# A change to a kernel

A Trainium2 kernel in raw Bass. Each change is traced through the code before it is run; then its result is given, and at the end why.

## The inputs

From the reference program:

~~~python
D_MODEL = 1024
BATCH = 1
SEQ = 256
DEPTH = 2
CHUNK = 64
Q_BLOCK = 128
N_GROUPS = 4
GROUP_WIDTH = D_MODEL // N_GROUPS
D_MIX = N_GROUPS * GROUP_WIDTH
HEAD_DIM = 64
N_HEADS_G = GROUP_WIDTH // HEAD_DIM
DIFF_D = HEAD_DIM // 2
Q_LORA = 256
KV_LORA = 128
QK_NOPE = 64
QK_ROPE = 32
V_HEAD = HEAD_DIM
ROPE_THETA = 10000.0
IDX_HEADS = 8
IDX_DIM = 32
TOPK_MAX = 256
BAND_CHUNKS = 8
REL_CLIP = 128
D_FF = 2816
N_EXPERTS = 8
TOP_K = 2
D_FF_EXPERT = 3584
N_DENSE = (DEPTH + 1) // 2
N_MOE = DEPTH // 2
EPS = 1e-6
IN_LAYOUT = (
    ('a_q', N_HEADS_G * 2 * DIFF_D), ('a_k', N_HEADS_G * 2 * DIFF_D), ('a_v', N_HEADS_G * 2 * DIFF_D),
    ('b_qd', Q_LORA), ('b_kvd', KV_LORA), ('b_kr', QK_ROPE),
    ('c_q', GROUP_WIDTH), ('c_k', GROUP_WIDTH), ('c_v', GROUP_WIDTH),
    ('c_qi', IDX_HEADS * IDX_DIM), ('c_ki', IDX_DIM), ('c_wi', IDX_HEADS),
    ('d_q', GROUP_WIDTH), ('d_k', GROUP_WIDTH), ('d_v', GROUP_WIDTH),
)
DEPTH_2 = 1
N_HEADS_NA = 8
GRID_W = 64
def setup_inputs(seed=0):
    out = dict(first_inputs(seed))
    for name, value in second_inputs(seed + 1).items():
        if name != "x":
            out[name + "_2"] = value
    return out
def setup_inputs(seed=0):
    import zlib
    import numpy as np
    out = dict(_drawn_inputs(seed))
    spreads = {}
    factors = {'mla_q_norm_g': 8.0, 'band_rel_bias': 2.978, 'ffn2_post_g_2': 3.524}
    for name, (base, spread) in spreads.items():
        noise = np.random.default_rng([zlib.crc32(name.encode()), seed]).standard_normal(out[name].shape)
        drawn = base * np.exp(spread * noise) if base else spread * noise
        out[name] = jnp.asarray(drawn.astype(out[name].dtype))
    for name, factor in factors.items():
        out[name] = (out[name] * factor).astype(out[name].dtype)
    return out
~~~

## The kernel

This version passes the check below. Parts that the changes do not touch are left out, as marked.

~~~python
import math
from contextlib import ExitStack
import concourse.bass as bass
import numpy as np
from concourse import mybir
F32 = mybir.dt.float32
F32R = mybir.dt.float32r
BF16 = mybir.dt.bfloat16
I32 = mybir.dt.int32
ALU = mybir.AluOpType
ACT = mybir.ActivationFunctionType
AX_X = mybir.AxisListType.X
P = 128
# ... lines 14 to 126 left out
def program(nc, d):
    with ExitStack() as ctx:
# ... lines 129 to 154 left out
        unit = sb("unit", [P, 2 * P])
        ident, ones = unit[:, 0:P], unit[:, P:2 * P]
# ... lines 157 to 163 left out
        rstd = sb("rstd", [P, 8])
        nmax = sb("nmax", [P, 2, 4])
        rden = sb("rden", [P, 3, 4])
        lamc = sb("lamc", [P, 8])
        w16 = sb("w16", [P, NB, 8])
        top8 = sb("top8", [P, 8])
        minus_half = sb("minus_half", [P, 8])
        flag = sb("flag", [1, 1], I32)
        ps = ctx.enter_context(nc.psum_tensor("ps", [P, 8, 512], F32))
        QK = {"A": arena[:, 0:1024], "B": arena[:, 0:2048], "latent": arena[:, 1024:1792], "C": arena[:, 2048:3584],
              "D": xt_words[:, 2304:3328], "N0": arena[:, 0:1024], "N1": arena[:, 1024:2048], "L0": arena[:, 2048:3072],
              "L1": arena[:, 3072:4096]}
        PR = arena[:, 4096:6144].rearrange("p (u s k) -> p u s k", u=2, s=4)
        UQ = arena[:, 6144:6912].rearrange("p (k n) -> p k n", k=2)
        UKV = arena[:, 6912:7424]
        PT = arena[:, 7424:8448].rearrange("p (h b q) -> p h b q", h=4, b=NB)
        proj_words = arena[:, N_WORK:]
        PROJ = proj_words.rearrange("p (b n) -> p b n", b=NB)
        XT = proj_words[:, 0:KT * T].rearrange("p (k n) -> p k n", k=KT)
        YB = proj_words[:, 0:NB * D].rearrange("p (b n) -> p b n", b=NB)
        XG = proj_words[:, XG_AT:XG_AT + D].rearrange("p (k s) -> p k s", k=KT)
        YE = proj_words[:, YE_AT:YE_AT + D]
        PSEL = proj_words[:, PS_AT:PS_AT + T].rearrange("p (b s) -> p b s", b=NB)
        CT = proj_words[:, CT_AT:CT_AT + T].rearrange("p (b s) -> p b s", b=NB)
        ada_acc = Z[:, 0:6 * D].rearrange("p (m n) -> p m n", m=6)
        ada_ring = Z[:, 6 * D:Z_WORDS].rearrange("p (s n) -> p s n", s=ADA_RING)
        final_g, f1_post_g = alibi[:, 0:D], band[:, 0:D]
        ada_places = [(proj_words if in_proj else arena)[:, word:word + CHW] for in_proj, word in ADA_AHEAD]
        na_bias = Z[:, NA_AT:NA_AT + 4096].rearrange("p (b g h k) -> p b g h k", b=2, g=2, h=4)
        dil_bias = Z[:, DIL_AT:DIL_AT + 4096].rearrange("p (b g h k) -> p b g h k", b=2, g=2, h=4)
        lnm = Z[:, LNM_AT:LNM_AT + 512].rearrange("p (b k) -> p b k", b=2)
        tri = Z[:, TRI_AT:TRI_AT + P]
        iota = Z[:, IOTA_AT:IOTA_AT + P]
        router = Z[:, RW_AT:RW_AT + 64].rearrange("p (k e) -> p k e", k=KT)
        def rt(i, n):
            return Z[:, RT_AT + i:RT_AT + i + n]
        r_logit = rt(0, 32).rearrange("p (b n) -> p b n", b=NB)
        r_marked = rt(32, 32).rearrange("p (b n) -> p b n", b=NB)
        r_top = rt(64, 16).rearrange("p (b n) -> p b n", b=NB)
        r_take = rt(80, 16).rearrange("p (b n) -> p b n", b=NB)
        r_sel = rt(96, 16).rearrange("p (b n) -> p b n", b=NB)
        r_exp = rt(112, 16).rearrange("p (b n) -> p b n", b=NB)
        r_comb = rt(128, 16).rearrange("p (b n) -> p b n", b=NB)
        r_rank = rt(176, 18).rearrange("p (b n) -> p b n", b=NB)
        r_nv1 = rt(160, 2)
        r_e2 = rt(162, 2)
        r_den = rt(164, 2)
        r_cnt = rt(166, 1)
        r_rk = rt(168, 2)
        r_cb = rt(170, 2)
        sgt = FS[:, 0:512].rearrange("p (b n) -> p b n", b=2)
        XGH = [XTH[:, a:a + 4, :].rearrange("p a (c s) -> p (a c) s", c=2) for a in (0, 4)]
        XGL = [XTL[:, a:a + 4, :].rearrange("p a (c s) -> p (a c) s", c=2) for a in (0, 4)]
        hbuf = FS[:, 512:1024].rearrange("p (b n) -> p b n", b=2)
        KB = xt_words[:, 0:768].rearrange("p (b h n) -> p b h n", b=2, h=4)
        squared = xt_words[:, 768:1024].rearrange("p (h e) -> p h e", h=4)
        den = xt_words[:, 4032:4088].rearrange("p (n h) -> p n h", h=4)
        root_diag = xt_words[:, 3840:4096].rearrange("p (b q) -> p b q", b=NB)
        wide_diag = proj_words[:, 4096:4608].rearrange("p (i b q) -> p i b q", i=2, b=NB)
        hT2H = XTH[:, 0:NB, :].rearrange("p b (f q) -> p b f q", f=2)
        hT2L = XTL[:, 0:NB, :].rearrange("p b (f q) -> p b f q", f=2)
        spare = [xt_words[:, at:at + D] for at in (0, D)]
        KIREP = xt_words[:, 1280:1536].rearrange("p (b n) -> p b n", b=NB)
        picks = [xt_words[:, 1536:1792].rearrange("p (i k) -> p i k", i=2),
                 xt_words[:, 1792:2304].rearrange("p (i k) -> p i k", i=2)]
        KI4 = FS[:, 0:1024].rearrange("p (h n) -> p h n", h=4)
        SEL = [FS[:, 1280:1408], FS[:, 1024:1280]]
        TR = xt_words[:, 1024:1280].rearrange("p (i h n) -> p i h n", i=4, h=4)
        junk = FS[:, 1280:1536]
# ... lines 233 to 239 stand in the diff
        ada_ahead = [sem(f"ada_ahead{i}") for i in range(len(ADA_AHEAD))]
        full_o = [sem(f"ring_full_overflow{i}") for i in range(RING)]
        lo_ready_o = sem("lo_ready_overflow")
        ada_full = [sem(f"ada_full{i}") for i in range(ADA_RING)]
        ada_half, ada_used = sem("ada_half"), sem("ada_used")
        cols_in, gates_in = sem("cols_in"), sem("gates_in")
        x_in, const_in, route_in, late_in, layer_in, rows_in, rows_in2 = (
            sem(n) for n in ("x_in", "const_in", "route_in", "late_in", "layer_in", "rows_in", "rows_in2"))
        out_done = sem("out_done")
        zero_ready, csilu_ready, lam_exp_in, lam_exp_out = (sem(n) for n in ("zero_ready", "csilu_ready", "lam_exp_in", "lam_exp_out"))
        mod_ps, mod_ready, mod_cols = sem("mod_ps"), sem("mod_ready"), sem("mod_cols")
        sq_ready, turnable, xt_ps, xt_ready = (sem(n) for n in ("sq_ready", "turnable", "xt_ps", "xt_ready"))
        gemm_out = sem("gemm_out")
        silu_ready, h_ready, hT_ps, hT_ready = (sem(n) for n in ("silu_ready", "h_ready", "hT_ps", "hT_ready"))
        y_part = sem("y_part")
        res_sq, x_ready = sem("res_sq"), sem("x_ready")
        fill_ps, filled = sem("fill_ps"), sem("filled")
        ki_cleared = sem("ki_cleared")
        b_sq, b_normed, b_roped, c_ready = (sem(n) for n in ("b_sq", "b_normed", "b_roped", "c_ready"))
        scores, biased, probs, combined, idx_added = (sem(n) for n in ("scores", "biased", "probs", "combined", "idx_added"))
        pT_ps, pT_ready, o_ps, mixed = (sem(n) for n in ("pT_ps", "pT_ready", "o_ps", "mixed"))
        route_ps, route_max, route_exp, route_sel, rank_ps, route_ready = (
            sem(n) for n in ("route_ps", "route_max", "route_exp", "route_sel", "rank_ps", "route_ready"))
        dve_chain, root_in, root_out, half_ready = (sem(n) for n in ("dve_chain", "root_in", "root_out", "half_ready"))
        moe_sems = []
        for sweep, tag in enumerate(("", "_overflow")):
            m = {n: sem("moe_" + n + tag) for n in (
                "sel_copied", "psel", "ct_ready", "xg_ps", "xg_full", "xg_hi", "xg_ready", "silu_ready",
                "h_ready", "hT_ps", "hT_hi", "hT_ready", "ct_ps", "ye_ready", "sc_ps", "sc_added",
                "x_done", "xg_done", "sq_done", "gated")}
            if sweep == 0:
                m.update(full=full, hi_ready=hi_ready, lo_ready=lo_ready, piece_done=piece_done,
                         first=piece_no(MOE_CHUNK), freed=piece_no(MOE_CHUNK))
            else:
                m.update(full=full_o, lo_ready=lo_ready_o, hi_ready=sem("hi_ready_overflow"),
                         piece_done=sem("piece_done_overflow"), first=0, freed=SPLITS)
            m["sweep"] = sweep
            moe_sems.append(m)
        stream, ada = d["stream"], d["ada"]
        def chunk_loaded(eng, m, local, turn):
            before = (MOE_CHUNK if m["sweep"] == 0 else 0) + local
            eng.wait_ge(m["full"][(MOE_CHUNK + local) % RING], turn * 16 + 16 * (before // RING + 1))
        def expert_piece(local, half):
            return (ring[:, (MOE_CHUNK + local) % RING, half * PIECE:(half + 1) * PIECE],
                    piece_no(MOE_CHUNK + local, half) % SPLITS)
        block = ctx.enter_context(nc.Block())
        @block.sync
        def _(sp):
            sp.dma_start(X[:, :, :], d["x"].rearrange("a (b p) n -> p (a b) n", p=P)).then_inc(x_in, 16)
            def load_chunks(first, count):
                def load(n, turn, s):
                    sp.wait_ge(lo_ready, turn * (2 * RING) + piece_no(n - RING, 2))
                    src = stream[bass.ds(turn * RING + n, 1)].rearrange("a p n -> (a p) n")
                    sp.dma_start(ring[:, n % RING, :], src).then_inc(full[n % RING], 16)
                stream_turns(sp, count, 1, first, load)
            for n in range(RING):
                if n in (0, 2):
                    sp.wait_ge(ada_ahead[2 if n == 0 else -1], 16)
                sp.dma_start(ring[:, n, :], stream[n]).then_inc(full[n], 16)
            load_chunks(RING, FFN1_CHUNK - RING)
            sp.wait_ge(route_ready, 1)
            over = sp.value_load(flag[0:1, 0:1], min_val=0, max_val=1)
            with sp.If(over > 0):
                sp.wait_ge(lo_ready, piece_no(FFN1_CHUNK))
                s0 = MOE_CHUNK % RING
                for n in range(RING):
                    sp.dma_start(ring[:, (s0 + n) % RING, :], stream[MOE_CHUNK + n]).then_inc(full_o[(s0 + n) % RING], 16)
                with sp.Fori(1, EXPERTS * EX_CHUNKS // RING) as turn:
                    for n in range(RING):
                        sp.wait_ge(lo_ready_o, turn * (2 * RING) + 2 * (n - RING + 1))
                        src = stream[bass.ds(turn * RING + (MOE_CHUNK + n), 1)].rearrange("a p n -> (a p) n")
                        sp.dma_start(ring[:, (s0 + n) % RING, :], src).then_inc(full_o[(s0 + n) % RING], 16)
                sp.wait_ge(lo_ready_o, 2 * EX_TOTAL)
            load_chunks(FFN1_CHUNK, N_CHUNKS - FFN1_CHUNK)
            out = d["out"].rearrange("a (b p) n -> p (a b) n", p=P)
            for b in range(NB):
                sp.wait_ge(x_ready, OUT_ROWS + 1 + b)
                sp.dma_start(out[:, b, :], X[:, b, :]).then_inc(out_done, 16)
            sp.wait_ge(out_done, 16 * NB)
        @block.gpsimd
        def _(pool):
            def load_ada(a, turn=0):
                before = a - ADA_RING if a >= ADA_EARLY + ADA_RING else a - ADA_EARLY
                pool.wait_ge(ada_used, turn * ADA_RING + (before + 1))
                src = ada[bass.ds(turn * ADA_RING + a, 1)].rearrange("a p n -> (a p) n")
                pool.dma_start(ada_ring[:, a % ADA_RING, :], src).then_inc(ada_full[a % ADA_RING], 16)
            def load_adas(first, count):
                with pool.Fori(0, count // ADA_RING) as turn:
                    for a in range(first, first + ADA_RING):
                        load_ada(a, turn)
            roots = [0]
            def root(lo, hi):
                roots[0] += 1
                pool.wait_ge(root_in, roots[0])
                pool.tensor_tensor(rstd[:, lo:hi], rstd[:, lo:hi], minus_half[:, lo:hi], ALU.pow).then_inc(root_out, 1)
            def rows_roots(lo=0):
                for b in range(NB):
                    root(lo + b, lo + b + 1)
            for a in range(ADA_RING):
                pool.dma_start(ada_ring[:, a, :], ada[a]).then_inc(ada_full[a], 16)
            for i, dst in enumerate(ada_places):
                pool.dma_start(dst, ada[ADA_RING + i]).then_inc(ada_ahead[i], 16)
            pool.memset(minus_half[:, :], -0.5).then_inc(half_ready, 1)
            pool.wait_ge(half_ready, 1)
            load_adas(ADA_EARLY, ADA_RING)
            rows_roots()
            for a in range(ADA_EARLY, ADA_MIX):
                load_ada(a + ADA_RING)
            pool.wait_ge(lam_exp_in, 1)
            pool.memset(KI4, 0.0).then_inc(ki_cleared, 1)
            root(0, 4)
            for b in range(NB):
                root(4, 8)
            for a in range(ADA_MIX, ADA_FFN):
                load_ada(a + ADA_RING)
            rows_roots()
            load_adas(ADA_RING + ADA_FFN, ADA_CHUNKS - ADA_RING - ADA_FFN)
            rows_roots()
            pool.wait_ge(gemm_out, gemm_outs(2) + 2)
            pool.memset(KI4, 0.0).then_inc(ki_cleared, 1)
            root(0, 4)
            for b in range(NB):
                root(4, 8)
            pool.wait_ge(mod_ready, 12)
            pool.dma_start(Z[:, TRI_AT:TRI_AT + 2 * P], d["tri_iota"]).then_inc(route_in, 16)
            pool.dma_start(Z[:, RW_AT:RW_AT + 64], d["router"]).then_inc(route_in, 16)
            rows_roots()
            pool.dma_start(Z[:, LNM_AT:LNM_AT + 512], d["lnm"]).then_inc(late_in, 16)
            pool.dma_start(Z[:, NA_AT:NA_AT + 4096], d["na"]).then_inc(late_in, 16)
            pool.dma_start(Z[:, DIL_AT:DIL_AT + 4096], d["dil"]).then_inc(late_in, 16)
            pool.dma_start(final_g, d["rows"][4:5, :].broadcast_to([P, D])).then_inc(rows_in, 16)
            pool.dma_start(f1_post_g, d["rows"][5:6, :].broadcast_to([P, D])).then_inc(rows_in, 16)
            root(4, 6)
            root(0, 2)
            pool.wait_ge(x_ready, 8)
            pool.dma_start(gate_mix[:, :], d["rows"][6:7, :].broadcast_to([P, D])).then_inc(rows_in2, 16)
            pool.dma_start(gate_ffn[:, :], d["rows"][7:8, :].broadcast_to([P, D])).then_inc(rows_in2, 16)
            for lo, hi in ((4, 5), (5, 6), (0, 1), (1, 2), (0, 2), (2, 4), (4, 5), (5, 6), (0, 1), (1, 2), (4, 5), (5, 6)):
                root(lo, hi)
# ... lines 379 to 385 stand in the diff
                                        source[:, b, kt * P:(kt + 1) * P], diag, start=True, stop=True)
            def turn_rows(t, source=X, between=None):
                for b in range(NB):
                    pe.wait_ge(turnable, TURNABLE[t] + 1 + b)
                    for kt in range(KT):
                        m = turned(source, root_diag[:, b, :], kt, b)
                        if b == NB - 1 and kt % 2 == 1:
                            m.then_inc(xt_ps, 1)
                    if b == 0 and between:
                        between()
            def turn_normed(t):
                for b in range(NB):
                    pe.wait_ge(turnable, TURNABLE[t] + 1 + b)
                    for kt in range(KT):
                        m = nc.tensor.transpose(ps[:, kt // 2, (kt % 2) * T + b * P:(kt % 2) * T + (b + 1) * P],
                                                XN[:, b, kt * P:(kt + 1) * P], ident[:, :])
                        if b == NB - 1 and kt % 2 == 1:
                            m.then_inc(xt_ps, 1)
            def turn_mixed(layer, j):
                pe.wait_ge(mixed, TURNED(layer, "D10") if j < 3 else TURNED.end(layer))
                for kt in (2 * j, 2 * j + 1):
                    for b in range(NB):
                        m = nc.tensor.transpose(ps[:, j, (kt % 2) * T + b * P:(kt % 2) * T + (b + 1) * P],
                                                XN[:, b, kt * P:(kt + 1) * P], ident[:, :])
                m.then_inc(xt_ps, 1)
            def turn_wide(j):
                pe.wait_ge(turnable, TURNABLE[8] + 2 * (1 + j // 2))
                for kt in (2 * j, 2 * j + 1):
# ... lines 414 to 419 stand in the diff
                nc.tensor.matmul(out, xh, wh, start=n, stop=False, skip_group_check=True)
                nc.tensor.matmul(out, xh, wl, start=False, stop=False, skip_group_check=True)
                return nc.tensor.matmul(out, xl, wh, start=False, stop=last, skip_group_check=True)
            def up_piece(chunk, half, banks, pair, t=None, first_rows=None):
                if t is not None:
                    pe.wait_ge(xt_ready, 4 * t + pair + 1)
                pe.wait_ge(lo_ready, piece_no(chunk, half) + 1)
                for b in range(NB):
                    for i in range(2):
                        kt = 2 * pair + i
                        xs = slice(b * P, (b + 1) * P)
                        m = product(ps[:, banks[b], :], XTH[:, kt, xs], XTL[:, kt, xs],
                                    (piece_no(chunk, half) % SPLITS, i * 512), kt == 0, kt == KT - 1)
                    if b == 0 and first_rows is not None:
                        m.then_inc(first_rows, 1)
                m.then_inc(piece_done, 1)
            def gate_modulation(layer):
                pe.wait_ge(ada_used, (24, ADA_CHUNKS)[layer])
                for half in range(2):
                    mod_row(2, half, half)
                mod_columns(3, 2)
                mod_columns(4, 2, 8, True)
                mod_row(5, 0, 3)
            def projection(g, t):
                for q in range(GEMM_GROUPS[g]):
                    if q >= 2:
                        pe.wait_ge(gemm_out, gemm_outs(g) + 2 * (q - 1))
                    banks = [4 + 2 * (q % 2) + b for b in range(NB)]
                    for pair in range(4):
                        up_piece(GEMM_CHUNK[g] + 2 * q + pair // 2, pair % 2, banks, pair, t if q == 0 else None)
            def out_projection(g, t):
                chunk = GEMM_CHUNK[g]
                for pair in range(4):
                    up_piece(chunk + pair // 2, pair % 2, (4, 5), pair, t)
                    if g < 5 and pair == 0:
                        turn_mixed(g // 2, 3)
                    if g == 5 and pair == 1:
                        turn_wide(2)
                        turn_wide(3)
                if g < 5:
# ... lines 460 to 466 stand in the diff
                n0 = FFN_CHUNK[i]
                h0 = FF_STEPS * i
                def turn_both():
                    for b in range(NB):
                        for f in range(2):
                            m = nc.tensor.transpose(ps[:, 6 + b, f * P:(f + 1) * P], hbuf[:, b, f * P:(f + 1) * P], ident[:, :])
                    m.then_inc(hT_ps, 1)
                def down_piece(chunk, f, first):
                    pe.wait_ge(lo_ready, piece_no(chunk, f) + 1)
                    for b in range(NB):
                        for half in range(2):
                            m = product(ps[:, 2 * b + half, :], hTH[:, b, f, :], hTL[:, b, f, :],
                                        (piece_no(chunk, f) % SPLITS, half * 512), first and f == 0, False)
                    m.then_inc(piece_done, 1)
                def last_down(chunk):
                    pe.wait_ge(hT_ready, h0 + FF_STEPS)
                    pe.wait_ge(lo_ready, piece_no(chunk, 2))
                    for b in range(NB):
                        for half in range(2):
                            for f in range(2):
                                m = product(ps[:, 2 * b + half, :], hT2H[:, b, f, :], hT2L[:, b, f, :],
                                            (piece_no(chunk, f) % SPLITS, half * 512), False, f == 1)
                                if (b, half) == (NB - 1, 1):
                                    m.then_inc(piece_done, 1)
                            if (b, half) != (NB - 1, 1):
                                m.then_inc(y_part, 1)
                for pair in range(4):
                    up_piece(n0 + pair // 2, pair % 2, (4, 5), pair, t)
                for s in range(FF_STEPS - 1):
                    n, k = n0 + 2 + 3 * s, h0 + 1 + s
                    for pair in range(4):
                        if pair == 0:
                            pe.wait_ge(h_ready, k)
                        up_piece(n + pair // 2, pair % 2, (4, 5), pair)
                        if pair == 0:
                            turn_both()
                    pe.wait_ge(hT_ready, k)
                    down_piece(n + 2, 0, s == 0)
                    if s == FF_STEPS - 2:
                        pe.wait_ge(h_ready, h0 + FF_STEPS)
                        turn_both()
                    down_piece(n + 2, 1, s == 0)
                last_down(n0 + FF_CHUNKS - 1)
            def mod_columns(m6, bank, at=0, last=False):
                for j in range(KT):
                    m = nc.tensor.matmul(ps[:, bank, at + j:at + j + 1], ada_acc[:, m6, j * P:(j + 1) * P], ones[:, 0:1],
                                         start=True, stop=True)
                if last:
                    m.then_inc(mod_ps, 1)
            def mod_row(m6, half, bank):
                    nc.tensor.matmul(ps[:, bank, :], ones[:, :], ada_acc[:, m6, half * 512:(half + 1) * 512],
                                     start=True, stop=True).then_inc(mod_ps, 1)
            def turned_tiles(layer, name, sources):
                if FILLED(layer, name) > 1:
                    pe.wait_ge(filled, FILLED(layer, name) - 1)
                for i, source in enumerate(sources):
                    for b in range(NB):
                        a = source(b)
                        m = nc.tensor.transpose(ps[0:a.shape[-1], 7, i * T + b * P:i * T + (b + 1) * P], a, ident[:, :])
                m.then_inc(fill_ps, 1)
            def fill(layer, name):
                col = {"A0": A_Q, "A1": A_K, "C0": C_Q, "C1": C_K, "C2": C_QI, "D0": D_Q, "D1": D_K, "B0": B_QD}.get(name)
                if layer == LAYERS:
                    col = (0, D)[int(name[2])] + (8 if name[0] == "L" else 0) * HD + int(name[1]) * T
                if name == "B0":
                    pe.wait_ge(b_normed, layer + 1)
                turned_tiles(layer, name, [lambda b, c=c: PROJ[:, b, c:c + P] for c in (col, col + P)])
            def fill_index_keys(layer):
                pe.wait_ge(c_ready, layer + 1)
# ... lines 536 to 621 left out
                score(layer, "I00")
                score(layer, "I01")
                fill_latent_keys(layer)
                turn(layer, "A01")
                latent_queries(layer, 0)
                score(layer, "A10")
                latent_queries(layer, 1)
                values(layer, "A01")
                latent_values(layer, 0)
                score(layer, "A11")
                latent_values(layer, 1)
                fill(layer, "C0")
                score(layer, "I10")
                fill_heads(layer, "B6")
                fill_heads(layer, "B7")
                score(layer, "I11")
                fill_heads(layer, "B8")
                turn(layer, "A11")
                fill_heads(layer, "B9")
                fill(layer, "D0")
                score(layer, "B00")
                score(layer, "B10")
                fill(layer, "D1")
                values(layer, "A11")
                score(layer, "D00")
                turn(layer, "B00")
                score(layer, "D10")
                values(layer, "B00")
                turn(layer, "B10")
                fill(layer, "C1")
                values(layer, "B10")
                turn(layer, "D00")
                score(layer, "C00")
                turn(layer, "D10")
                values(layer, "D00")
                score(layer, "C10")
                values(layer, "D10")
                turn(layer, "C00")
                turn_mixed(layer, 0)
                values(layer, "C00")
                turn_mixed(layer, 1)
                turn(layer, "C10")
                turn_mixed(layer, 2)
                values(layer, "C10")
            def wide_attention():
                names = SCORED.names(LAYERS)
                pe.wait_ge(gemm_out, gemm_outs(2 * LAYERS + 1))
                for name in FILLED.names(LAYERS)[0:2]:
                    fill(LAYERS, name)
                score(LAYERS, names[0])
                for name in FILLED.names(LAYERS)[2:4]:
                    fill(LAYERS, name)
                score(LAYERS, names[1])
                for n, name in enumerate(names):
                    turn(LAYERS, name)
                    if n + 2 < len(names):
                        score(LAYERS, names[n + 2])
                    if n + 4 < len(names):
                        fill(LAYERS, FILLED.names(LAYERS)[n + 4])
                    if n == len(names) - 1:
                        turn_wide(0)
                        turn_wide(1)
                    values(LAYERS, name)
            def route():
                pe.wait_ge(route_in, 32)
                for kt in range(KT):
                    if kt % 2 == 0:
                        pe.wait_ge(xt_ready, 4 * 5 + kt // 2 + 1)
                    for b in range(NB):
# ... lines 691 to 702 stand in the diff
                    return expert_piece(local, half)[1]
                def ups(local, n, turn, e_pieces, pairs):
                    held = (n // EX_STEPS) % 2
                    for pair in pairs:
                        slot = piece(local + pair // 2, pair % 2, turn, e_pieces)
                        for i in range(2):
                            kt = 2 * pair + i
                            mm = product(ps[:, 4 + n % 2, :], XGH[held][:, kt, :], XGL[held][:, kt, :], (slot, i * 512),
                                         kt == 0, kt == KT - 1)
                        mm.then_inc(m["piece_done"], 1)
                def turn_h(par):
                    for f in range(2):
                        mm = nc.tensor.transpose(ps[:, 6 + par, f * P:(f + 1) * P], hbuf[:, par, f * P:(f + 1) * P], ident[:, :])
                    mm.then_inc(m["hT_ps"], 1)
                def downs(local, n, turn, e_pieces):
                    par = n % 2
                    for f in range(2):
                        slot = piece(local, f, turn, e_pieces)
                        for half in range(2):
                            mm = product(ps[:, half, :], hTH[:, par, f, :], hTL[:, par, f, :], (slot, half * 512),
                                         n % EX_STEPS == 0 and f == 0, n % EX_STEPS == EX_STEPS - 1 and f == 1)
                        mm.then_inc(m["piece_done"], 1)
                def turn_selection(number):
                    pe.wait_ge(m["psel"], number)
                    pe.wait_ge(m["ct_ready"], number)
                    for b in range(NB):
                        mm = nc.tensor.transpose(ps[:, 6, T + b * P:T + (b + 1) * P], PSEL[:, b, :], ident[:, :])
                    mm.then_inc(m["ct_ps"], 1)
                def gather(number):
                    pe.wait_ge(m["psel"], number)
                    for j in range(KT):
                        for b in range(NB):
                            mm = nc.tensor.matmul(ps[:, 2 + j // 4, (j % 4) * P:(j % 4 + 1) * P],
                                                  XN[:, b, j * P:(j + 1) * P], PSEL[:, b, :], start=b == 0, stop=b == 1)
                        if j % 4 == 3:
                            mm.then_inc(m["xg_ps"], 1)
                def scatter(b, bank):
                    for half in range(2):
                        mm = nc.tensor.matmul(ps[:, bank + half, :], CT[:, b, :], YE[:, half * 512:(half + 1) * 512],
                                              start=True, stop=True)
                    mm.then_inc(m["sc_ps"], 1)
                def step(c, pair, t):
                    k = pair * (2 * EX_STEPS) + t * 2 + c
                    pieces = pair * (4 * EX_CHUNKS)
                    e = pair * 2 + c // EX_STEPS
                    if c % EX_STEPS == 0:
                        pe.wait_ge(m["xg_ready"], 2 * e + 2)
                    ups(3 * c - 1, c, t, pieces, range(1))
                    pe.wait_ge(m["h_ready"], k)
                    turn_h(1 - c % 2)
                    ups(3 * c - 1, c, t, pieces, range(1, 4))
                    if c > 3 and c % EX_STEPS == 1:
                        pe.wait_ge(m["ye_ready"], e)
                        scatter(0, 2)
                    if c > 3 and c % EX_STEPS == 2:
                        pe.wait_ge(m["sc_added"], e * 2)
                        scatter(1, 2)
                    pe.wait_ge(m["hT_ready"], k)
                    downs(3 * c + 1, c - 1, t, pieces)
                def expert_events(c, pair, last):
                    e = pair * 2 + c // EX_STEPS
                    if c % EX_STEPS == 3:
                        turn_selection(e + 1)
                    if c % EX_STEPS == 5 and not last:
                        pe.wait_ge(m["sc_added"], e * 2 + 1)
                        gather(e + 2)
                def two_experts(pair, last):
                    for c in range(4, 2 * EX_STEPS + 4 * (not last)):
                        step(c, pair, 0)
                        expert_events(c, pair, last and c >= EX_STEPS)
                if m["sweep"] == 1:
                    for _ in range(SPLITS):
                        mark(m["piece_done"])
                gather(1)
                for part in range(2):
                    pe.wait_ge(m["xg_ready"], part + 1)
                    ups(0, 0, 0, 0, range(2 * part, 2 * part + 2))
                for c in (1, 2, 3):
                    step(c, 0, 0)
                    expert_events(c, 0, False)
                if m["sweep"] == 0:
                    for pair in range(EXPERTS // 2 - 1):
                        two_experts(pair, False)
                else:
                    with pe.Fori(0, EXPERTS // 2 - 1) as pair:
                        two_experts(pair, False)
                two_experts(EXPERTS // 2 - 1, True)
                n = EXPERTS * EX_STEPS - 1
                pe.wait_ge(m["h_ready"], n + 1)
                turn_h(n % 2)
                pe.wait_ge(m["hT_ready"], n + 1)
                downs(EX_TOTAL - 1, n, 0, 0)
                pe.wait_ge(m["ye_ready"], EXPERTS)
                scatter(0, 2)
                scatter(1, 0)
                pe.wait_ge(m["x_done"], NB)
            pe.wait_ge(zero_ready, 1)
            pe.wait_ge(cols_in, 32)
# ... lines 801 to 811 stand in the diff
            turn_rows(3, between=lambda: mod_columns(1, 4, 8, True))
# ... lines 813 to 818 stand in the diff
            pe.wait_ge(route_ready, 1)
# ... lines 820 to 832 stand in the diff
        def _(act):
            def loads(pairs, s):
                for dst, src in pairs:
                    act.dma_start(dst, src).then_inc(s, 16)
            loads([(cols[:, :], d["cols"])], cols_in)
            loads([(unit[:, :], d["unit"])], cols_in)
            act.wait_ge(cols_in, 32)
            act.activation(csilu[:, :], cols[:, COL["c"]:COL["c"] + KT], ACT.Silu).then_inc(csilu_ready, 1)
            const_pairs = [(lam_in, d["lam"].broadcast_to([P, 256]).rearrange("p (l n) -> p l n", l=LAYERS)),
                           (gate_mix[:, :], d["rows"][0:1, :].broadcast_to([P, D])),
                           (gate_ffn[:, :], d["rows"][1:2, :].broadcast_to([P, D])),
                           (gdiff[:, :, :].rearrange("p l n -> p (l n)"), d["gdiff"].broadcast_to([P, LAYERS * HD])),
                           (cossin[:, :, :, :].rearrange("p b c n -> p (b c n)"), d["cossin"]),
                           (alibi[:, :], d["alibi"]), (cmask[:, :], d["cmask"]), (band[:, :], d["band"][0])]
            def squares(t, b):
                if t == 0:
                    act.wait_ge(x_in, 16)
                else:
                    act.wait_ge(x_ready, X_READY[t] + 1 + b)
                act.activation(XN[:, b, :], X[:, b, :], ACT.Square, accum_out=ss[:, b:b + 1]).then_inc(sq_ready, 1)
            def wide_squares(half, b):
                act.wait_ge(mixed, TURNED(LAYERS, ("N", "L")[half] + f"{b}1"))
                cs = slice(half * 512, (half + 1) * 512)
                act.activation(YB[:, b, cs], XN[:, b, cs], ACT.Square,
                               accum_out=ss[:, 2 * half + b:2 * half + b + 1]).then_inc(sq_ready, 1)
            def result_squares(src, b):
                act.activation(XN[:, b, :], src, ACT.Square, accum_out=ss[:, 4 + b:5 + b]).then_inc(res_sq, 1)
            def split_hi(chunk, half, turn=0):
                if half == 0:
                    act.wait_ge(full[chunk % RING], turn * 16 + 16 * (chunk // RING + 1))
                p = piece_no(chunk, half)
                if p >= SPLITS:
                    act.wait_ge(piece_done, turn * (2 * RING) + (p - SPLITS + 1))
                act.activation(WH[:, p % SPLITS, :], ring[:, chunk % RING, half * PIECE:(half + 1) * PIECE],
                               ACT.Copy).then_inc(hi_ready, 1)
            def ahead_hi(first, pieces):
                for p in pieces:
                    split_hi(first + p // 2, p % 2)
            def xt_split_hi(t, j):
                ks = slice(2 * j, 2 * j + 2)
                if t in GAIN:
                    act.wait_ge(xt_ps, 4 * t + j + 1)
                    for i in range(2):
                        at = COL[GAIN[t]] + 2 * j + i
                        ins = act.activation(XTH[:, 2 * j + i, :], ps[:, j, i * T:(i + 1) * T], ACT.Copy,
                                             scale=cols[:, at:at + 1])
                elif t in (1, 4):
                    act.wait_ge(xt_ps, 4 * t + j + 1)
                    ins = act.activation(XTH[:, ks, :].rearrange("p k n -> p (k n)"), ps[:, j, :], ACT.Copy)
                else:
                    act.wait_ge(xt_full, XT_FULL[t] + j + 1)
                    ins = act.activation(XTH[:, ks, :], XT[:, ks, :], ACT.Copy)
                ins.then_inc(xt_hi, 1)
            def projection(g, t):
                def copy_out(q):
                    act.wait_ge(piece_done, piece_no(GEMM_CHUNK[g] + 2 * q + 1, 2))
                    for b in range(NB):
                        act.activation(PROJ[:, b, q * 512:(q + 1) * 512], ps[:, 4 + 2 * (q % 2) + b, :],
                                       ACT.Copy).then_inc(gemm_out, 1)
                for j in range(4):
                    xt_split_hi(t, j)
                for q in range(1, GEMM_GROUPS[g]):
                    for i in range(4):
                        split_hi(GEMM_CHUNK[g] + 2 * q + i // 2, i % 2)
                        if i == 3:
                            copy_out(q - 1)
                    if g == 0 and q == 1:
                        loads(const_pairs, const_in)
                copy_out(GEMM_GROUPS[g] - 1)
            def out_projection(g):
# ... lines 903 to 1248 left out
        def _(dve):
# ... lines 1250 to 1273 left out
            def mod_columns(first, layer, number, bank):
# ... lines 1275 to 1277 left out
                nc.vector.tensor_tensor(modc[:, to:to + 16], ps[:, bank, 0:16], cols[:, at:at + 16],
                                        ALU.add).then_inc(mod_ready, 1)
                dve.wait_ge(mod_ready, number)
# ... lines 1281 to 1285 left out
            def mod_rows(gate, bias, number, banks):
                for half in range(2):
                    dve.wait_ge(mod_ps, number + half)
                    cs = slice(half * 512, (half + 1) * 512)
                    nc.vector.tensor_tensor(gate[:, cs], ps[:, banks[half], :], bias[:, cs], ALU.add).then_inc(mod_ready, 1)
# ... lines 1291 to 1356 left out
            def out_gated(layer):
# ... lines 1358 to 1366 left out
                dve.wait_ge(mod_ready, 6 * layer + 3)
# ... lines 1368 to 1712 left out
            def experts(m):
# ... lines 1714 to 1745 left out
                def add_scattered(number, b, bank):
                    dve.wait_ge(m["sc_ps"], number)
                    nc.vector.scalar_tensor_tensor(YB[:, b, :], ps[:, bank:bank + 2, :].rearrange("p j n -> p (j n)"),
# ... lines 1749 to 1827 left out
            nc.vector.memset(zero[:, :], 0.0).then_inc(zero_ready, 1)
# ... lines 1829 to 1923 left out
def arrays_of(i):
# ... lines 1925 to 1966 left out
    out = dict(
        x=i["x"], stream=stream, ada=ada, cols=cols, rows=rows,
        lam=i["diff_lambda"].reshape(1, 256), gdiff=i["diff_norm_g"].reshape(1, 128),
        unit=np.concatenate([np.eye(P), np.ones((P, P))], axis=1), cossin=cossin,
# ... lines 1971 to 1986 left out
~~~

## The check

Each version is built for the chip and then run in the instruction-level simulator with its race detector on. The run must end, and the outputs must be finite and agree with the reference within bounds. A version can fail by a data race, a semaphore race, a deadlock, NaN or inf, wrong values, a read of memory that it has not written, or a refusal by the build. The simulator fills memory that was never written with NaN and refuses most reads of bytes that still belong to an earlier tile. The race detector takes semaphore waits and drains, with what follows from them, as order. Queue order serves between TensorE's matmuls and transposes, except in the row-tile case below; on another engine it does not order a compute instruction's write after an earlier compute instruction's read, whatever the distance. It also counts as data races, when nothing orders them, two engines on one PSUM bank and 32-partition quadrant, reads included; two matmuls from different row tiles of one tiling mode into one bank and quadrant; and two Pool instructions in which different Q7 cores both read or both write the same 16 partitions, the cores being counted from each operand's start partition. A wait on an engine's compute instruction covers its earlier compute instructions. Most reads of SBUF or PSUM bytes last written under another tensor's name are refused, padding included.

## Change 1, to the kernel above

~~~diff
--- before.py
+++ after.py
@@ -233,7 +233,7 @@
         lam_in = FS[:, 0:256].rearrange("p (l n) -> p l n", l=LAYERS)
         lam_pr = FS[:, 256:384].rearrange("p (l n) -> p l n", l=LAYERS)
         zero = sb("zero", [1, P], BF16)
-        finite = unit[0:1, :].bitcast(BF16)
+        dense = unit[:, :].bitcast(BF16)
         full = [sem(f"ring_full{i}") for i in range(RING)]
         hi_ready, lo_ready, piece_done = sem("hi_ready"), sem("lo_ready"), sem("piece_done")
         xt_full, xt_hi, hT_hi, latent_in = (sem(n) for n in ("xt_full", "xt_hi", "hT_hi", "latent_in"))
@@ -379,7 +379,7 @@
         @block.tensor
         def _(pe):
             def mark(s):
-                nc.tensor.matmul(ps[0:1, 7, 0:2], zero[:, 0:1], finite[:, 0:2], start=True, stop=True,
+                nc.tensor.matmul(ps[0:1, 7, 0:2], zero[:, 0:1], dense[0:1, 0:2], start=True, stop=True,
                                  skip_group_check=True).then_inc(s, 1)
             def turned(source, diag, kt, b):
                 return nc.tensor.matmul(ps[:, kt // 2, (kt % 2) * T + b * P:(kt % 2) * T + (b + 1) * P],
@@ -414,6 +414,9 @@
                     for b in range(NB):
                         m = turned(XN, wide_diag[:, j // 2, b, :], kt, b)
                 m.then_inc(xt_ps, 1)
+            def keep_busy(count, bank):
+                for _ in range(count):
+                    nc.tensor.matmul(ps[:, bank, :], dense[:, 0:P], dense, start=True, stop=True, skip_group_check=True)
             def product(out, xh, xl, at, n, last):
                 slot, c = at
                 wh, wl = WH[:, slot, c:c + 512], WL[:, slot, c:c + 512]
@@ -460,7 +463,7 @@
                     gate_modulation(g // 2)
                 for pair in range(4):
                     if g < 5 and pair == 3:
-                        pe.wait_ge(mod_ready, 6 * (g // 2) + 2)
+                        pe.wait_ge(mod_ready, 6 * (g // 2) + 3)
                         mod_row(5, 1, 0)
                     up_piece(chunk + 2 + pair // 2, pair % 2, (6, 7), pair, None, y_part if pair == 3 else None)
             def ffn(i, t):
@@ -691,12 +694,14 @@
                         m = nc.tensor.matmul(ps[:, 6 + b, 0:8], XT[:, kt, b * P:(b + 1) * P], router[:, kt, :],
                                              start=kt == 0, stop=kt == KT - 1)
                 m.then_inc(route_ps, 1)
+                keep_busy(5, 5)
                 pe.wait_ge(route_sel, 1)
                 nc.tensor.matmul(ps[:, 7, 0:8], tri, r_sel[:, 0, :], start=True, stop=True)
                 nc.tensor.matmul(ps[:, 7, 8:16], tri, r_sel[:, 1, :], start=True, stop=False)
                 nc.tensor.matmul(ps[:, 7, 8:16], ones[:, :], r_sel[:, 0, :], start=False, stop=True)
                 nc.tensor.matmul(ps[:, 7, 16:24], ones[:, :], r_sel[:, 0, :], start=True, stop=False)
                 nc.tensor.matmul(ps[:, 7, 16:24], ones[:, :], r_sel[:, 1, :], start=False, stop=True).then_inc(rank_ps, 1)
+                keep_busy(5, 5)
             def experts(m):
                 def piece(local, half, turn, e_pieces):
                     pe.wait_ge(m["lo_ready"], turn * (2 * RING) + e_pieces + (m["first"] + 2 * local + half + 1))
@@ -801,11 +806,13 @@
             turn_rows(0)
             pe.wait_ge(ada_used, ADA_EARLY // 2)
             mod_columns(0, 6)
+            keep_busy(24, 5)
             pe.wait_ge(ada_used, ADA_EARLY)
             mod_columns(1, 6, 8, True)
             projection(0, 0)
             attention(0)
             out_projection(1, 1)
+            keep_busy(8, 1)
             turn_rows(2)
             ffn(0, 2)
             mod_columns(0, 4)
@@ -813,6 +820,7 @@
             projection(2, 3)
             attention(1)
             out_projection(3, 4)
+            keep_busy(8, 1)
             turn_normed(5)
             route()
             experts(moe_sems[0])
@@ -820,13 +828,16 @@
             over = pe.value_load(flag[0:1, 0:1], min_val=0, max_val=1)
             with pe.If(over > 0):
                 experts(moe_sems[1])
+            keep_busy(30, 5)
             pe.wait_ge(turnable, TURNABLE[6] + NB)
             turn_rows(6, YB)
             ffn(1, 6)
+            keep_busy(12, 5)
             turn_rows(7)
             projection(4, 7)
             wide_attention()
             out_projection(5, 8)
+            keep_busy(14, 1)
             turn_rows(9)
             ffn(2, 9)
         @block.scalar
~~~

### Trace

**Step 1. The hunks in order.**
- `finite` (partition 0 of `unit`, as BF16) becomes `dense`, all 128 partitions as BF16, [128, 512].
- `mark` reads `dense[0:1, 0:2]` and still writes bank 7.
- New `keep_busy(count, bank)`: matmuls of `dense[:, 0:P]` and `dense` into a whole bank, with no semaphore.
- `out_projection`: the wait on `mod_ready` goes from 6·layer+2 to 6·layer+3.
- `route`: five matmuls into bank 5 after `route_ps`, five more after `rank_ps`.
- Main sequence: bank 5 with 24, 30 and 12 matmuls; bank 1 with 8, 8 and 14.

**Step 2. Are the operands legal and written?** `unit` is [P, 256] F32 by the `[P, 2 * P]` shape, 1024 bytes a partition, so its BF16 view has 512 columns. The stationary operand is [128, 128] and the moving one [128, 512], both BF16. The output is 512 fp32, 2 KiB, exactly one bank. 1.0 in fp32 is 0x3F800000, whose halves are BF16 0 and 1.0, so every product is finite. The bytes come from `loads([(unit[:, :], d["unit"])], cols_in)`, and PE executes `pe.wait_ge(cols_in, 32)` before any call. Both DMAs on `cols_in` add up to 32, so the full count covers `unit`. `mark` gets the same [1, 2] bytes as before. The new operands introduce no unwritten read.

**Step 3. Does the changed wait hang?** The count of `mod_ready` per layer, from the PE producers: initial columns 1; `mod_row(2, 0, 0)` and `mod_row(2, 1, 1)` give 2 and 3; columns 3/4 give 4; `mod_row(5, 0, 3)` and `mod_row(5, 1, 0)` give 5 and 6. Layer 0 thus uses 1..6 and layer 1 uses 7..12, which agrees with the Pool's `wait_ge(mod_ready, 12)`. Value 3 is the second trip of the DVE loop in `mod_rows`, which needs only `mod_ps` number+1. PE issued that increment in `gate_modulation`, before pair 0 of the second half. Nothing stands between trips 0 and 1 of that loop except this wait. Reaching 2 therefore leads on to 3 without help from pair 3. The call site is in left-out lines, but the loop body is printed, so no cycle arises. The same argument holds for 9 in layer 1.

**Step 4. Bank 1 after `out_projection(1, 1)`.** Who reads bank 1 last? First, `turn_mixed(0, 1)` wrote it for the X splits; `up_piece` with pair 1 waited for `xt_ready` 4·1+2, and pairs 2 and 3 waited higher. Then `mod_row(2, 1, 1)` wrote it, and DVE reads `ps[:, banks[half], :]` with half 1, incrementing `mod_ready` to 3 on that very instruction. With the old wait of 2 this read would have been open against `keep_busy(8, 1)`. The new wait closes it before pair 3. Later writes are columns 3/4 into bank 2, (5, 0) into bank 3 and (5, 1) into bank 0; y stands in banks 4 to 7. Bank 1 has no other live reader or data.

The next user is `turn_rows(2)`, on PE, with start=True in `turned`. It overwrites the filler. After `out_projection(3, 4)` the numbers are 4·4+2 for `xt_ready` and 9 for `mod_ready`, followed by `turn_normed(5)`, whose transposes overwrite bank 1.

**Step 5. Bank 1 after `out_projection(5, 8)`.** There is no gate modulation with g = 5. `turn_wide(1)` writes bank 1 through `kt // 2`, with kt 2 and 3. Pair 1 of the first half waits for `xt_ready` 34, so the evacuation of bank 1 is over. `turn_wide(2)` and `turn_wide(3)` go to banks 2 and 3. Could attention still be reading bank 1? `turn_wide(1)` is issued before the last `values`, and its data must survive it, so that `values` cannot write bank 1. Earlier reads had to be over for `turn_wide(1)` itself. The fourteen fillers meet no reader.

**Step 6. Bank 5 at the start.** `mod_columns(0, 6)` puts finished groups in bank 6, columns 0 to 7. The fillers clear bits in bank 5 only, so bank 6 keeps its columns. `turn_rows(0)` uses banks 0 to 3. Bank 5 has had no PE writer yet in the printed lines, so there is no result for another engine to read. `projection(0, 0)` then starts banks 4 and 5 with `kt == 0`.

**Step 7. Bank 5 in `route`.** Bank 5 held y of row block b = 1, first half; bank 7 held its second half. `turn_normed(5)` waits for `TURNABLE[5] + 1 + b` with b = 1, and XN of that block is normalised from X after y was added. Hence both halves were consumed. The router's own matmul into bank 7 depends on the same fact. The second five calls come before `gather(1)` in banks 2 and 3; `ups` with n = 0 uses bank 4 and n = 1 bank 5, with start at kt = 0. The route results read by DVE are in banks 6 and 7, apart from the filler.

**Step 8. Bank 5 after the experts.** EX_STEPS is 3584 / 256 = 14, so the last n is 8·14−1 = 111, and 4 + 111 % 2 = 5. That is a true suspicion: ACT and DVE read this very bank for the last hidden tile. It is closed by `pe.wait_ge(m["h_ready"], n + 1)`: `hbuf` of that step is the product of the activated gate and the up half, so both reads precede it. Then come banks 0 to 3 for `scatter`, and `x_done`. Whether the overflow branch runs or not, the thirty fillers follow that wait.

**Step 9. Bank 5 after `ffn(1, 6)`.** The last `up_piece` into (4, 5) precedes `pe.wait_ge(h_ready, h0 + FF_STEPS)`, and `turn_both` reads both row blocks of `hbuf`, so the count must cover b = 1. y stands in banks 0 to 3, which twelve fillers in bank 5 leave alone. Next, `projection(4, 7)` restarts bank 5.

**Step 10. Accumulation bits and groups.** The PSUM page of the Trainium skill says `first_mm` clears the bits of its whole bank and quadrants. No group is half done in bank 1 or 5 at any call: the last product there had stop set, or its result was already read. Every printed following writer begins with start=True. All are full-array matmuls (K = 128, M = 128), so two row tiles do not meet; `mark`'s small one is in bank 7.

**Step 11. Neighbours.** The fillers increment nothing, so all counts stand. TensorE matmuls complete in program order, as the TensorE page says, so writes within PE keep order. A left-out use of the name `finite` would stop the build; the printed lines show none remaining.

**Step 12. Weighing.** No fault was found. The riskiest access is `keep_busy(8, 1)` against the DVE read of gate half 1; it is closed by `pe.wait_ge(mod_ready, 6 * (g // 2) + 3)`. Second is bank 5 after expert step 111, closed by the `h_ready` wait. The remaining doubt lies in left-out ACT and DVE lines. The forecast is a pass.

Verdict before the run: it passes the check (chance of passing: 91 in 100).

### Result

The version passed the check. It also gave the right result on a Trainium2 chip.

## Why change 1 passed

A near version failed with a data race:

~~~text
PsumBankConflict: PSUM bank conflict (core 0): PE WRITE(ps) and the earlier DVE READ(ps) both use PSUM bank 1, partitions 0-31, and nothing orders them: the earlier instruction is DVE instruction #264 and engine PE is only synchronized with DVE instructions through #263.
Prior Instruction I-20206 : DVE TensorTensor wait:S[mod_ps]>=3 out=[dt.float32@gate_mix_set+512:[[1024, 128], [1, 512]]] in=[dt.float32@ps_set+512:[[4096, 128], [1, 512]], dt.float32@gate_mix_set+512:[[1024, 128], [1, 512]]] op=AluOpType.add  update:S[mod_ready]++1
[cut]
~~~

From that version to this one:

~~~diff
--- before.py
+++ after.py
@@ -464,5 +464,5 @@
                 for pair in range(4):
                     if g < 5 and pair == 3:
-                        pe.wait_ge(mod_ready, 6 * (g // 2) + 2)
+                        pe.wait_ge(mod_ready, 6 * (g // 2) + 3)
                         mod_row(5, 1, 0)
                     up_piece(chunk + 2 + pair // 2, pair % 2, (6, 7), pair, None, y_part if pair == 3 else None)
~~~

The new filler could most easily break on PSUM bank 1 after `out_projection`. There `mod_row(2, half, half)` has put the second gate half into bank 1, and DVE reads it in `mod_rows` with `dve.wait_ge(mod_ps, number + half)`.

The code gives the counts. In layer 0 the columns bring `mod_ready` to 1, gate half 0 (bank 0) to 2 and half 1 (bank 1) to 3. A wait for 2 protects only bank 0, which `mod_row(5, 1, 0)` overwrites. The wait for 3 covers the bank 1 read, and PE passes it before `keep_busy(8, 1)`. Layer 1 has the same relation at 9.

The near version's message names that read: `wait:S[mod_ps]>=3`, output `gate_mix_set+512`, bank 1. DVE instruction #264 was open while PE was synchronized only through #263, likely the half 0 add. The PE writer is not named; it is likely the first matmul of `keep_busy(8, 1)`.

The kernel before the change also waited for 2, but its next printed bank 1 write was in `turn_rows(2)`, behind `pe.wait_ge(turnable, ...)`. `out_gated` has `dve.wait_ge(mod_ready, 6 * layer + 3)`; the lines joining it to `turnable` are left out.

The deciding rule, from the PSUM page and the check, is that two engines on one bank and quadrant need an order even when one only reads.

The trace in hindsight. The forecast was right. Step 4 decided it: it named the DVE read of gate half 1, the old wait that left it open and the new wait that closes it, which is the pair of the near version's message. Step 3 counted `mod_ready` correctly: 3 and 9, with 12 as the end of layer 1. The values 34 for `xt_ready` and 111 for the last expert step also recount.



Steps 5, 7, 8 and 9 rested partly on left-out ACT and DVE lines, and step 5 also on the left-out `values`. The pass settles for the checker that those bank 1 and bank 5 reads were ordered, and that no left-out use of `finite` stopped the build.

To carry over. When filler matmuls without a semaphore are put into a PSUM bank, find the last read of that bank by another engine and check that PE has already waited for that increment or for a later one that implies it; a count one lower may cover only the neighbouring bank.
